# A change to a kernel

A Trainium2 kernel in raw Bass. Each change is traced through the code before it is run; then its result is given, and at the end why.

## The inputs

From the reference program:

~~~python
D_MODEL = 1024
BATCH = 1
SEQ = 256
DEPTH = 2
N_MEM = 256
EPS = 1e-6
NEG_INF = -1e30
Q_BLOCK = 128
DIFF_HEADS = 8
DIFF_QK_DIM = 64
DIFF_V_DIM = 2 * DIFF_QK_DIM
DIFF_QK_WIDTH = 2 * DIFF_HEADS * DIFF_QK_DIM
DIFF_WIDTH = DIFF_HEADS * DIFF_V_DIM
DIL_GROUPS = ((128, 1), (512, 4), (2048, 16))
N_DIL_GROUPS = len(DIL_GROUPS)
DIL_HEADS = 4
DIL_HEAD_DIM = 128
DIL_WIDTH = DIL_HEADS * DIL_HEAD_DIM
DIL_QKV_WIDTH = N_DIL_GROUPS * DIL_WIDTH
MEM_HEADS = 4
MEM_HEAD_DIM = 128
MEM_WIDTH = MEM_HEADS * MEM_HEAD_DIM
N_BRANCH = 3
REL_BUCKETS = 32
REL_MAX_DIST = 1024
N_BIAS_HEADS = DIFF_HEADS + N_DIL_GROUPS * DIL_HEADS
IN_SIZES = (DIFF_QK_WIDTH, DIFF_QK_WIDTH, DIFF_WIDTH, DIFF_WIDTH,
            DIL_QKV_WIDTH, DIL_QKV_WIDTH, DIL_QKV_WIDTH, DIL_WIDTH,
            MEM_WIDTH, MEM_WIDTH, N_BRANCH * D_MODEL)
N_IN = sum(IN_SIZES)
DEPTH_2 = 4
N_MIXERS = 3
HEAD_DIM = 64
RMS_EPS = 1e-6
SWA_Q_HEADS = D_MODEL // HEAD_DIM
SWA_KV_HEADS = SWA_Q_HEADS // 4
def setup_inputs(seed=0):
    out = dict(first_inputs(seed))
    for name, value in second_inputs(seed + 1).items():
        if name != "x":
            out[name + "_2"] = value
    return out
def setup_inputs(seed=0):
    import zlib
    import numpy as np
    out = dict(_drawn_inputs(seed))
    spreads = {}
    factors = {'g_norm': 3.313,
     'g_mem': 8.0,
     'swa_sinks_2': 8.0,
     'gla_b_gate_2': 5.036,
     'gla_head_norm_2': 5.271}
    for name, (base, spread) in spreads.items():
        noise = np.random.default_rng([zlib.crc32(name.encode()), seed]).standard_normal(out[name].shape)
        drawn = base * np.exp(spread * noise) if base else spread * noise
        out[name] = __import__('jax').numpy.asarray(drawn.astype(out[name].dtype))
    for name, factor in factors.items():
        out[name] = (out[name] * factor).astype(out[name].dtype)
    return out
~~~

## The kernel

This version passes the check below. Parts that the changes do not touch are left out, as marked.

~~~python
import math
from contextlib import ExitStack
import numpy as np
import concourse.bass as bass
from concourse import mybir
F32 = mybir.dt.float32
F32R = mybir.dt.float32r
ALU = mybir.AluOpType
ACT = mybir.ActivationFunctionType
AXX = mybir.AxisListType.X
P = 128
D = 1024
# ... lines 13 to 15 left out
EPS = 1e-6
# ... lines 17 to 20 left out
NSPL = 7
# ... lines 22 to 76 left out
    up = (j[:, None] <= j[None, :]).astype(np.float32)
# ... lines 78 to 88 left out
    def up(self, event, by=1):
        name = event[0]
        self.n[name] = self.n.get(name, 0) + by
        if self.real:
            assert self.value[event] == self.n[name], event
        else:
            assert event not in self.value, event
            self.value[event] = self.n[name]
        return self.handle(name), by
    def at(self, event):
        if self.real:
            return self.handle(event[0]), self.value[event]
        return self.handle(event[0]), 0
class Engine:
    def __init__(self, e):
        self.e, self.met = e, {}
    def wait_ge(self, sem, value):
        if self.e is not None and self.met.get(id(sem), 0) < value:
            self.met[id(sem)] = value
            self.e.wait_ge(sem, value)
    def then_inc(self, sem, by):
        return self
# ... lines 111 to 114 left out
    def activation(self, out, a, func, bias=0.0, scale=1.0, accum=None):
        return self.e.activation(out, a, func, bias=bias, scale=scale, accum_out=accum) if self.e else self
    def tensor_copy(self, out, a):
        return self.e.tensor_copy(out, a) if self.e else self
    def tensor_tensor(self, out, a, b, op):
        return self.e.tensor_tensor(out, a, b, op) if self.e else self
    def tensor_scalar(self, out, a, s1, s2, op0, op1=None):
        if not self.e:
            return self
        return self.e.tensor_scalar(out, a, s1, None, op0) if op1 is None else self.e.tensor_scalar(out, a, s1, s2, op0, op1)
    def scalar_tensor_tensor(self, out, a, s, b, op0, op1):
        return self.e.scalar_tensor_tensor(out=out, in0=a, scalar=s, in1=b, op0=op0, op1=op1) if self.e else self
    def tensor_reduce(self, out, a, op, negate=False):
        return self.e.tensor_reduce(out, a, AXX, op, negate=negate) if self.e else self
    def reciprocal(self, out, a):
        return self.e.reciprocal(out, a) if self.e else self
# ... lines 131 to 136 left out
        self.ps, self.S, self.W = ps, S, W
# ... lines 138 to 141 left out
        self.ps, self.S, self.W = s.ps[:, k, :], s.S[:, 520 * k:520 * k + 514], s.W[:, 768 * k:768 * k + 512]
# ... lines 143 to 145 left out
        self.hi, self.lo = hi, lo
        self.tok = [[[], []] for _ in range(8)]
        self.tok_hi = [[[], []] for _ in range(8)]
        self.free = [[] for _ in range(8)]
# ... lines 150 to 160 left out
        self.A, self.b0 = A, b0
        self.hi, self.lo = A.hi[:, b0:8, :], A.lo[:, b0:8, :]
# ... lines 163 to 182 left out
        self.i, self.r, self.ld, self.n, self.ada, self.ends, self.land = i, r, ld, n, ada, None, 0
class Memory:
    def __init__(self, nc, ctx, I, C, out):
        def sb(name, shape, dt=F32):
            return ctx.enter_context(nc.sbuf_tensor(name, shape, dt))
        self.I, self.C, self.out = I, C, out
        self.raw = sb("raw", [P, NRAW, 2, 512])
        self.whi = sb("whi", [P, NSPL, 2, 512], F32R)
        self.wlo = sb("wlo", [P, NSPL, 2, 512], F32R)
        self.X = sb("X", [P, 2, D])
# ... lines 193 to 209 left out
        self.S = [sb(f"S{j}", [P, 1040]) for j in range(2)]
        self.W = [sb(f"W{j}", [P, 1536]) for j in range(2)]
        self.GB = [ctx.enter_context(nc.psum_tensor(f"G{i}", [P, 512], F32)) for i in range(4)]
        self.AB = [ctx.enter_context(nc.psum_tensor(f"A{i}", [P, 2, 512], F32)) for i in range(2)]
        self.kvs = nc.dram_tensor("kv_scratch", (2, P, D), F32, kind="Internal").ap()
        self.mrows = nc.dram_tensor("mod_rows", (4, 64, P), F32, kind="Internal").ap()
        self.scratch = nc.dram_tensor("bias_scratch", (20, 64, 512), F32, kind="Internal").ap()
def cseg(w, r0, nk, segs):
    res, at = [], 0
    for c0, n in segs:
# ... lines 220 to 292 left out
def turning(key):
    name, last = key[0], key[-1]
# ... lines 295 to 320 left out
class Order:
    def __init__(self, M, tally, eng):
        self.M, self.e, self.at, self.up = M, Engine(eng), tally.at, tally.up
        self.HT, self.OT = TA(M.HTh, M.HTl), TA(M.OTh, M.OTl)
# ... lines 325 to 328 left out
        self.pfree, self.pbusy = [[] for _ in range(NB)], [False] * NB
        self.smn, self.nid = 0, 0
        self.pend, self.live, self.place, self.age = [], [None] * 2, list(self.slots), 0
        self.stream = weight_stream(M.I)
        self.piece, self.half, self.halves, self.adaq, self.held, self.steps = 0, 0, [], [], 0, 0
        self.raw_free, self.todo, self.freed, self.landed = [[] for _ in range(NRAW)], [], [-9] * NRAW, -9
        self.spl_free = [[] for _ in range(NSPL)]
        self.acc = None
        self.modq, self.mod_ev, self.deferred, self.scr, self.step = [], {}, [], [], None
        self.bias_free, self.bias_at = [[] for _ in range(6)], list(range(6))
        self.w16_free = []
        self.mkvb = []
        self.later, self.rests, self.early, self.soon, self.seats = [], [], None, [], False
        self.seat, self.clk, self.loose = None, {"PE": 0, "DVE": 0, "ACT": 0}, []
        self.afree, self.aheld, self.bclk = [[] for _ in range(4)], [False] * 4, [0] * 8
    def h_none(self, *a):
        pass
    h_load = h_memset = h_piece = h_split = h_rest = h_ada = h_ada_tr = h_ada_sum = h_ada_mod = h_mm = h_mm1 = h_none
# ... lines 347 to 353 stand in the diff
        return sem, self.nid
    def gbank(self):
        if self.seats:
            g = min((self.bclk[g], self.gage[g], g) for g in range(4) if not self.gheld[g])[2]
            self.gage[g], self.bclk[g] = max(self.gage) + 1, max(self.bclk[g], self.clk["PE"]) + 0.7
            return g
# ... lines 360 to 362 left out
    def smc(self, n):
        if self.smn % SM + n > SM:
            self.smn += SM - self.smn % SM
        a = self.smn % SM
        self.smn += n
        return self.M.sm[:, a:a + n]
    def blk(self, n):
        return Blk(self, n)
    def mk_blk(self, n):
        def fits():
            return any(not any(self.pbusy[k:k + n]) for k in range(NB - n + 1)) and (
                self.pbusy.count(False) >= n + 2 or not self.busy())
        if self.seats and self.busy() and not fits():
            self.advance(lambda: fits() or not self.busy())
        return Blk(self, n)
    def busy(self):
        return bool(self.pend) or bool(self.loose) or any(x is not None for x in self.live)
    def spend(self, engine, us, ready=0):
# ... lines 381 to 406 left out
    def advance(self, done=None):
        while done is None or not done():
# ... lines 409 to 444 left out
            at, _, engine, us, bank, u = min(can, key=lambda x: x[:2])
# ... lines 446 to 460 left out
    def heads(self, name, t, bias=False, **kw):
# ... lines 462 to 464 left out
        for kc in range(w):
# ... lines 466 to 551 left out
        p.ends = self.spend("ACT", 1.05, p.land)
# ... lines 553 to 560 left out
        done = ("ve_ada", p.ada)
# ... lines 562 to 575 left out
        for k, (_, n, _) in enumerate(self.halves):
# ... lines 577 to 601 left out
    def take(self, key, ahead=True):
        if ahead:
            self.refill()
        elif not self.halves:
            self.refill(1)
        k, n, lo = self.halves.pop(0)
        assert k == key, (k, key)
        for p in [p for p in self.todo if p.ada is None and p.n == n]:
            self.put(p)
        self.held += 1
        self.steps += 1
        return n, lo
    def give(self, n, used):
        self.held -= 1
        self.spl_free[n % NSPL] = [used]
    def ada_sums(self, age=6, least=1):
        while self.adaq and self.steps - self.adaq[0][4] >= age and self.gheld.count(False) > least:
            l, u, b, acc, _ = self.adaq.pop(0)
# ... lines 620 to 623 left out
            tot, added = self.smc(4), ("ac_ada", (l, u))
# ... lines 625 to 638 left out
        tr, have = self.new("pe_tr"), self.new("ac_tr")
# ... lines 640 to 649 left out
        b.tok = [self.load("POOL", f"mr{l}_{c}", b.a, src.unsqueeze(0).to_broadcast([P, D]), b.w + [self.mod_ev[l]])]
# ... lines 651 to 657 left out
        for _ in range(2):
# ... lines 659 to 700 left out
        done = self.new("ve_ev")
        self.spend("DVE", 0.7, self.spend("ACT", 0.62, self.clk["PE"]))
        self.h_silu(blk.a[:, g * 512:g * 512 + 512], ps[:, :], full, blk.w, self.new("ac_ev"), done)
        blk.tok = blk.tok + [done]
        return [done]
    def load(self, queue, name, dst, src, waits=()):
# ... lines 707 to 709 left out
    def mean(self, t, N):
        q, done = self.smc(1), self.new("ve_n")
        self.h_mean(q, N.n4[:, 2 * t:2 * t + 1], N.n4[:, 2 * t + 1:2 * t + 2], N.sq[t], done)
        return q, done
    def rstd(self, q, have, r=None):
        r = self.smc(1) if r is None else r
        done = self.new("po_r")
        self.h_pow(q, r, have, done)
        return r, done
    def square(self, N, t, u, src, ready, tmp):
        done = self.new("ac_sq")
# ... lines 721 to 726 left out
        c, done = slice(u * 512, u * 512 + 512), self.new("ve_n")
        self.h_xa(N.row[t].a[:, c], src, N.A.a[:, c], ready, N.A.tok + N.row[t].w, done)
        N.row[t].tok = N.row[t].tok + [done]
    def row_gain(self, name, src, queue="POOL"):
        b = self.mk_blk(4)
        b.tok = [self.load(queue, name, b.a, src.unsqueeze(0).to_broadcast([P, D]), b.w)]
        return b
    def rstd_of(self, ss, n, mult, ready):
        ms, r = self.smc(n), self.smc(n)
        mean, done = self.new("ve_n"), self.new("po_r")
# ... lines 737 to 739 left out
        g, tr = self.gbank(), self.new("pe_tr")
        self.h_tr(g, src, ready, self.gfree[g], tr)
        return g, tr
    def affine(self, t, c, g, tr, scol, bcol, ctok, hn=False):
        tmp, have = self.mk_blk(2), self.new("ac_tr" if c else "ve_tr")
# ... lines 745 to 747 left out
    def split_tr(self, t, c, g, dst, tmp, have, const=1.0):
        hi, lo = self.new("ac_tr"), self.new("ve_tr")
# ... lines 750 to 757 left out
    def to_T(self, src, ready, dst, scol=None, bcol=None, const=1.0, ctok=(), nk=8, hn=False):
# ... lines 759 to 791 left out
    def normed(self, N, factor=None):
# ... lines 793 to 822 left out
    def setup(self):
        M, I, C = self.M, self.M.I, self.M.C
# ... lines 825 to 907 left out
        for r, _ in u["bias"]:
# ... lines 909 to 1056 left out
        done = [self.new("ve_n"), self.new("ve_n")]
# ... lines 1058 to 1062 left out
        M, I, memb, b0, d0, self.trmem = self.M, self.M.I, self.memb, self.mk_blk(8), [], []
# ... lines 1064 to 1076 left out
        self.xtok = [[self.tx], [self.tx]]
# ... lines 1078 to 1083 left out
        N, d1 = Norm(self, self.gn), [None, None]
# ... lines 1085 to 1118 left out
    def layer1(self, l):
        M, I = self.M, self.M.I
        HT, OT, gemm = self.HT, self.OT, self.gemm
# ... lines 1122 to 1179 left out
        for hf in range(2):
            vb = self.mk_blk(4)
            gemm(HT, 0, ("diff", l, hf, 2), D, "TT", self.ev_copy(vb))
            gb = self.mk_blk(4)
# ... lines 1184 to 1198 left out
        def gate_of(i, u):
            gb = self.mk_blk(4)
# ... lines 1201 to 1208 left out
        def y_of(key, b0, K, u, gb, first):
            last = []
            def ev(g, ps, full):
# ... lines 1212 to 1216 left out
                added = None if first else self.new("ve_ev" if end else "po_ev")
# ... lines 1218 to 1226 left out
        for u in range(2):
            gb = gate_of(2, u)
# ... lines 1229 to 1231 left out
        for u in range(2):
            gb = gate_of(1, u)
# ... lines 1234 to 1239 left out
        N = Norm(self, self.row_gain("gn1", I["g_norm"][1]) if l == 0 else None)
        def resid(u):
            def ev(t, ps, full):
                read = self.residual(None, u, t, ps[:, :], full, N, l == 0 and u * t == 1)
# ... lines 1244 to 1257 left out
        last = self.apart(HT, ("wo", l, 1), resid(1))
# ... lines 1259 to 1262 left out
        gb = self.row_gain("gf", I["g_final"])
        N2 = self.modulated(0, 0)
        xg, by_gain = [self.mk_blk(4) for _ in range(2)], [[], []]
# ... lines 1266 to 1273 left out
        def both_norms(t):
            m, have = self.mean(t, N)
            q, sums, total = self.smc(2), self.new("ve_n"), self.new("ve_n")
            self.h_mean2(q, m, N2.n4[:, 2 * t:2 * t + 1], N2.n4[:, 2 * t + 1:2 * t + 2], N2.sq[t], have, sums, total)
            r2 = self.rstd(q[:, 1:2], total)
            r1[t] = self.rstd(m, have)
# ... lines 1280 to 1282 left out
        def make(t):
            part = then(t)
            r, tr = r1[t]
            for u in range(2):
                c, done = slice(u * 512, u * 512 + 512), self.new("ve_n")
                self.h_by(M.X[:, t, c], xg[t].a[:, c], r, [tr] + by_gain[t], done)
                self.xtok[t] = self.xtok[t] + [done]
            xg[t].release(self.xtok[t])
# ... lines 1291 to 1303 stand in the diff
        xs = self.M.X[:, t, u * 512:u * 512 + 512]
        if gb is None:
            self.h_addx(xs, ps, full, list(self.xtok[t]), added)
            read = added
        else:
            self.h_resid(xs, tmp, ps, gb.a[:, u * 512:u * 512 + 512], full, gb.tok, list(self.xtok[t]), read, added)
        N.nx[t].append(added)
        def sums():
            self.square(N, t, u, xs, added, tmp)
            if N.B is not None:
                self.times_gain(N, t, u, xs, added)
# ... lines 1315 to 1318 left out
        return [read]
    def swa_head(self, l):
        M, j = self.M, l // 3
# ... lines 1322 to 1327 left out
        def rope_bank(ps, t, blk, c0, nh, full):
            tmp = self.blk(2)
            read, done = self.new("ve_ev"), self.new("po_ev")
# ... lines 1331 to 1340 left out
        def ev_kv(t, ps, full):
            read, done = rope_bank(ps, t, kvb, t * 512, 4, full)
# ... lines 1343 to 1349 left out
    def sit(self, pairs, spare, three=True, slack=0.1):
# ... lines 1351 to 1365 left out
    def swa_layer(self, l):
# ... lines 1367 to 1374 left out
        for u in range(2):
# ... lines 1376 to 1379 left out
            def ev_q(t, ps, full, u=u, qt=qt, q=q, qT=qT):
                at = self.spend("DVE", 1.5, self.clk["PE"]) + 1.5
                read, done = rope_bank(ps, t, qt[t], 0, 8, full)
# ... lines 1383 to 1407 left out
        lo = self.new("ve_ev")
# ... lines 1409 to 1413 left out
        g, full = self.gbank(), self.new("pe_nar")
# ... lines 1415 to 1420 left out
    def gla_layer(self, l):
        M, V, R, st = self.M, [self.glaV, None], [None, None], {"n": [0, 0]}
# ... lines 1423 to 1427 left out
        aT, wg, bgt, tmp = self.mk_blk(1), self.mk_blk(2), self.mk_blk(2), self.mk_blk(4)
        tw = self.load("POOL", "wgu", wg.a[0:16, :], M.I["gla_w_gate_up_2"][0], wg.w)
        tb = self.load("POOL", "bgt", bgt.a, M.I["gla_b_gate_2"].to_broadcast([P, 512]), bgt.w)
        g, full = self.narrow()
        F = {"g": g, "full": full, "aT": aT, "wg": wg, "tw": tw, "bgt": bgt, "tb": tb, "la": la, "tmp": tmp}
        self.h_glaz(0, F)
        self.gfree[g] = [("ve_gla", 0)]
        def gate():
# ... lines 1436 to 1453 left out
        for h in range(4):
# ... lines 1455 to 1462 left out
            give = [keep[-1].release] if h > 1 else []
# ... lines 1464 to 1483 left out
        def end():
            self.rise()
            last = [x for t in range(2) for x in self.OT.tok[7][t]]
# ... lines 1487 to 1495 left out
        M, vb, st = self.M, [self.foxv, None], {"t": [], "n": [0, 0]}
# ... lines 1497 to 1500 left out
        g, full = self.narrow()
        F = {"g": g, "full": full, "zt": zt, "fb": fb, "tbf": tbf, "z8": z8, "cum": cb.a, "tcm": tcm}
# ... lines 1503 to 1518 left out
        done = []
# ... lines 1520 to 1553 left out
    def out_proj(self, l, end):
# ... lines 1555 to 1574 left out
        gb = self.mod_row(l, 16)
        N = self.modulated(l, 1)
        ws = {}
# ... lines 1578 to 1598 left out
        last = ([part(0, u, h) for u in range(2) for h in range(2)], [part(1, 0, 0)],
# ... lines 1600 to 1612 left out
    def ffn(self, l):
        M, OT = self.M, self.OT
# ... lines 1615 to 1634 left out
        for v in range(1, 11):
# ... lines 1636 to 1638 left out
            def ev(g, ps, full):
# ... lines 1640 to 1644 left out
                self.h_gu(1, ps[:, :], full, tmp, None, keep["g"], u, (b0, OT.waits(b0, 2)), hi, lo, v == 10)
# ... lines 1646 to 1650 left out
            if v == 6:
                gb = self.mod_row(l, 40)
# ... lines 1653 to 1663 left out
            if v == 8:
                N = self.modulated(l + 1, 0) if l < 3 else Norm(self, self.row_gain("fn", M.I["final_norm_2"]))
            if v < 10:
                down(v - 1)
        ws = {}
        def part(t, v, ns, late=False):
            def f():
# ... lines 1671 to 1680 left out
                def resid():
                    fr = self.residual(gb, ns[0], t, M.AB[t][:, ns[0], :], done, N, t == 1 and not late and l < 3)
                    self.slots[t].ps_free = fr if ns[0] == 0 else self.slots[t].ps_free + fr
                    if t and ns[0]:
                        gb.release(N.nx[0] + N.nx[1])
# ... lines 1686 to 1689 left out
            return f
        last = ([part(0, 8, (0, 1)), part(0, 9, (0, 1)), part(0, 10, (0,)), part(0, 10, (1,))],
                [part(1, 8, (0, 1)), part(1, 9, (0, 1))], [part(1, 10, (0,)), part(1, 10, (1,), l < 3)])
        if l < 3:
            head = (self.swa_head, self.gla_head, self.fox_head)[(l + 1) % 3](l + 1)
            self.turn(last, self.normed(N), head)
            return None
# ... lines 1697 to 1705 stand in the diff
    def run(self):
        M = self.M
        self.setup()
        for l in range(2):
            self.layer1(l)
        for l in range(4):
# ... lines 1712 to 1715 left out
        self.h_end(stored, self.scr)
class Apart:
    def __init__(self, o, A, key, evac):
        self.o, self.A, self.key, self.evac, self.steps, self.ns, self.g, self.ahead = o, A, key, evac, 4, [], None, True
# ... lines 1720 to 1730 left out
        n, lo = self.ns[i]
        done = (("pe_first", "pe_w")[t], n)
# ... lines 1733 to 1753 left out
        self.tok = []
    def release(self, toks):
        for j in range(self.k, self.k + self.n):
            self.o.pbusy[j] = False
            self.o.pfree[j] = list(toks)
class Norm:
    def __init__(self, o, A, B=None):
        self.n4, self.A, self.B, self.nx, self.sq, self.row = o.smc(4), A, B, [[], []], [[], []], [None, None]
# ... lines 1762 to 1764 left out
        self.S, self.W = a[:, 0:1024], a[:, 1024:2304]
        self.S_free = self.W_free = [x for r in o.bias_free for x in r]
class TensorE(Order):
    def three(self, o, a, w, start, stop):
        self.e.matmul(o, a[0], w[0], start, False)
        self.e.matmul(o, a[0], w[1], False, False)
        return self.e.matmul(o, a[1], w[0], False, stop)
    def h_mm(self, A, kb, s, lo, modes, gs, start, end, free, used, first):
        e, M = self.e, self.M
# ... lines 1774 to 1811 left out
        e, M = self.e, self.M
# ... lines 1813 to 1826 left out
    def h_ada_tr(self, g, b, acc, free, summed):
        e, M = self.e, self.M
        for t in free:
            e.wait_ge(*self.at(t))
        e.wait_ge(*self.at(acc))
# ... lines 1832 to 1836 left out
        e, M = self.e, self.M
# ... lines 1838 to 1843 left out
        e, M = self.e, self.M
# ... lines 1845 to 1850 left out
        e, M = self.e, self.M
# ... lines 1852 to 1859 left out
        e, M = self.e, self.M
# ... lines 1861 to 1867 left out
        e, M = self.e, self.M
# ... lines 1869 to 1872 left out
        e, M = self.e, self.M
# ... lines 1874 to 1877 left out
        e, M = self.e, self.M
# ... lines 1879 to 1886 left out
        e, M = self.e, self.M
# ... lines 1888 to 1894 left out
        e, M, HT = self.e, self.M, self.HT
# ... lines 1896 to 1899 left out
        for kc in range(8):
# ... lines 1901 to 1905 left out
        e, M = self.e, self.M
# ... lines 1907 to 1922 left out
        e, M = self.e, self.M
# ... lines 1924 to 1928 left out
    def h_down(self, b, s, lo, free, start, used):
        e, M, OT = self.e, self.M, self.OT
# ... lines 1931 to 1933 left out
        for t in range(2):
            a = (OT.hi[:, b, t * P:t * P + P], OT.lo[:, b, t * P:t * P + P])
            for n in range(2):
                mm = self.three(M.AB[t][:, n, :], a, (M.whi[:, s, n, :], M.wlo[:, s, n, :]), start, False)
        mm.then_inc(*self.up(used))
    def h_down1(self, t, ns, b, s, lo, end, done):
        e, M, OT = self.e, self.M, self.OT
        e.wait_ge(*self.at(lo))
        for x in OT.tok[b][t]:
            e.wait_ge(*self.at(x))
        a = (OT.hi[:, b, t * P:t * P + P], OT.lo[:, b, t * P:t * P + P])
# ... lines 1945 to 1950 stand in the diff
            b = u["b"]["lg", 0]
            lg = M.AB[b // 2 - 2]
            for x in u["q"].tok + u["k"].tok + self.bank_free(b) + self.bank_free(b + 1):
                e.wait_ge(*self.at(x))
            for t in range(2):
                for m in range(2):
                    c = j * 256 + t * P
# ... lines 1958 to 1981 left out
        e, M, sl, h, B = self.e, self.M, u["sl"], u["h"], u["B"]
# ... lines 1983 to 2008 left out
    def h_dil(self, u, what, kc):
        e, M, sl, hh, B = self.e, self.M, u["sl"], u["h"], u["B"]
        j = hh % 2
        W = sl.W[:, :].rearrange("p (n q) -> p n q", n=6)
# ... lines 2013 to 2040 left out
        e, M, sl, t = self.e, self.M, u["sl"], u["t"]
# ... lines 2042 to 2089 left out
        e, M, sl, h, t = self.e, self.M, u["sl"], u["h"], u["t"]
# ... lines 2091 to 2123 left out
        ps = self.bank_ps(b)
# ... lines 2125 to 2127 left out
class ScalarE(Order):
    def h_split(self, s, src, ld, free, hi):
# ... lines 2130 to 2133 left out
        e.activation(self.M.whi[:, s], src, ACT.Copy).then_inc(*self.up(hi))
    def h_copy(self, out, ps, full, free, done):
# ... lines 2136 to 2139 left out
        e.activation(out, ps, ACT.Copy).then_inc(*self.up(done))
    def h_silu(self, out, ps, full, free, tanh, done):
# ... lines 2142 to 2145 left out
        e.activation(out, ps, ACT.Tanh, scale=0.5).then_inc(*self.up(tanh))
    def h_tanh(self, out, ps, full, free, done):
# ... lines 2148 to 2151 left out
        e.activation(out, ps, ACT.Tanh, scale=0.5).then_inc(*self.up(done))
    def h_square(self, tmp, xs, added, out, done):
        e = self.e
        e.wait_ge(*self.at(added))
        for t in tmp.w:
            e.wait_ge(*self.at(t))
        e.activation(tmp.a, xs, ACT.Square, scale=1.0 / 32, accum=out).then_inc(*self.up(done))
    def h_cols(self, g, g2, vr, ab, ready, trs, tcols, tadb, th, tanh, tc8):
        e = self.e
        e.wait_ge(*self.at(tcols))
        e.activation(th, self.M.cols[:, COL["c"]:COL["c"] + 8], ACT.Tanh, scale=0.5).then_inc(*self.up(tanh))
# ... lines 2163 to 2166 left out
    def h_affine(self, g, tmp, c, hn, scol, bcol, tr, ctok, done):
# ... lines 2168 to 2172 left out
        for i in range(4):
            kc = i % 2 if hn else 4 * c + i
            a = e.activation(tmp.a[:, i * P:i * P + P], self.M.GB[g][:, i * P:i * P + P], ACT.Identity,
                             bias=0.0 if bcol is None else bcol[:, kc:kc + 1], scale=scol[:, kc:kc + 1])
        a.then_inc(*self.up(done))
    def h_split_tr(self, hi_ap, lo_ap, src, const, have, free, hi, lo):
# ... lines 2179 to 2182 left out
        e.activation(hi_ap, src, ACT.Copy, scale=1.0 if const is None else const).then_inc(*self.up(hi))
    def h_mod_T(self, g, b, l, free, ready, tr, have):
# ... lines 2185 to 2188 left out
        e.activation(b.a[0:64, 0:P], self.M.GB[g][0:64, 0:P], ACT.Copy).then_inc(*self.up(have))
    def h_kvT(self, g, t, kvb, ready, kT, free, tr, done):
# ... lines 2191 to 2193 left out
        e.activation(kT.a.rearrange("p (n c) -> p n c", n=4)[:, :, t * P:t * P + P],
                     self.M.GB[g][:, :].rearrange("p (n c) -> p n c", n=4), ACT.Copy).then_inc(*self.up(done))
    def h_qT(self, g, t, qt, ready, qT, free, tr, done):
        self.h_kvT(g, t, qt, ready, qT, free, tr, done)
    def h_w16(self, src, tl, hi, lo, prev):
# ... lines 2199 to 2202 left out
        e.activation(self.M.w16h, src, ACT.Copy).then_inc(*self.up(hi))
    def h_sel(self, b, tsel, done):
        self.e.wait_ge(*self.at(tsel))
        self.e.activation(self.M.sel[:, :], b.a[:, 0:16], ACT.Copy).then_inc(*self.up(done))
    def soft_log(self, tmp, ready, key):
        e = self.e
        e.wait_ge(*self.at(ready))
        e.activation(tmp, tmp, ACT.Exp, scale=-1.0).then_inc(*self.up(("ac_log", (key, 0))))
        e.wait_ge(*self.at(("ac_log", (key, 0))))
        e.activation(tmp, tmp, ACT.Ln, bias=1.0).then_inc(*self.up(("ac_log", (key, 1))))
# ... lines 2213 to 2216 left out
    def h_foxz(self, i, F):
        e, M = self.e, self.M
        if i == 1:
            self.soft_log(F["fb"].a[:, 64:96], ("ve_log", "fox"), "fox")
        elif i == 3:
            for t in [("pe_fox", 3)] + self.w16_free:
                e.wait_ge(*self.at(t))
            e.activation(M.w16[:, :], M.GB[F["g"]][:, 0:256], ACT.Copy).then_inc(*self.up(("ac_fox", 3)))
        elif i == 4:
            e.wait_ge(*self.at(("ve_fox", 4)))
            e.activation(M.w16[64:128, :], F["zt"].a[64:128, :], ACT.Copy).then_inc(*self.up(("ac_fox", 4)))
    def h_gu0(self, ps, tmp, act, full, free, tanh, gated, u):
# ... lines 2229 to 2232 left out
        e.activation(tmp.a[:, 0:256], ps[:, 0:256], ACT.Tanh, scale=0.5).then_inc(*self.up(tanh))
    def h_gu(self, part, ps, full, tmp, tanh, gated, u, dst, hi, lo, end):
        e, OT = self.e, self.OT
        if part == 0:
            e.wait_ge(*self.at(full))
            for t in tmp.w:
                e.wait_ge(*self.at(t))
            e.activation(tmp.a[:, 0:512], ps, ACT.Tanh, scale=0.5).then_inc(*self.up(tanh))
            return
        b0, free = dst
        e.wait_ge(*self.at(u))
        for t in free:
# ... lines 2245 to 2250 stand in the diff
            S4 = sl.S[:, 0:1024].rearrange("p (n k) -> p n k", n=4)
            e.wait_ge(*self.at(u.ev("ve", "max")))
            for n in range(4):
                ex = e.activation(S4[:, n, :], S4[:, n, :], ACT.Exp, bias=u["nm"][:, n:n + 1], accum=u["su"][:, n:n + 1])
            ex.then_inc(*self.up(u.ev("ac", "e")))
        elif what == "cp":
            for x in [u.ev("pe", "tr")] + sl.W_free:
                e.wait_ge(*self.at(x))
            e.activation(sl.W[:, 0:512], self.bank_ps(u["b"]["tr", 0]), ACT.Copy).then_inc(*self.up(u.ev("ac", "w")))
        elif what == "sq":
            e.wait_ge(*self.at(u.ev("pe", "pv")))
            for t in range(2):
                sq = e.activation(sl.W[:, 1024 + t * P:1024 + t * P + P], self.bank_ps(u["b"]["pv", 0])[:, t * P:t * P + P],
                                  ACT.Square, accum=u["ss"][:, t:t + 1])
            sq.then_inc(*self.up(u.ev("ac", "sq")))
    def h_mem(self, u, what):
        e, sl, h = self.e, u["sl"], u["h"]
        if what == "exp":
# ... lines 2269 to 2272 left out
            for t in range(2):
                ex = e.activation(S[:, t, :], p2[:, t, :], ACT.Exp, bias=u["nm2"][:, t:t + 1], scale=128 ** -0.5,
                                  accum=u["su"][:, t:t + 1])
            ex.then_inc(*self.up(u.ev("ac", "e")))
        elif what == "cp":
            for x in [u.ev("pe", "tr")] + sl.W_free:
                e.wait_ge(*self.at(x))
            e.activation(sl.W[:, 0:512], self.bank_ps(u["b"]["tr", 0]), ACT.Copy).then_inc(*self.up(u.ev("ac", "w")))
        elif what == "hi":
            self.round_head(u, h)
    def round_head(self, u, b):
# ... lines 2284 to 2286 left out
        e.activation(self.OT.hi[:, b, :], u["tmp"].a, ACT.Copy).then_inc(*self.up(u.ev("ac", "hi")))
    def h_dil(self, u, what, kc):
        e, sl = self.e, u["sl"]
        if what == "exp":
            e.wait_ge(*self.at(u.ev("ve", f"max{kc}")))
            e.activation(sl.S[:, 0:768], sl.S[:, 0:768], ACT.Exp, bias=u["nm"],
                         accum=u["su"]).then_inc(*self.up(u.ev("ac", f"e{kc}")))
        elif what == "cp":
# ... lines 2295 to 2298 left out
            W = sl.W[:, :].rearrange("p (n q) -> p n q", n=6)
            ps = self.bank_ps(u["b"]["tr", kc])[:, 0:(n1 - n0) * P].rearrange("p (n q) -> p n q", q=P)
            e.activation(W[:, n0:n1, t * P:t * P + P], ps, ACT.Copy).then_inc(*self.up(u.ev("ac", f"w{kc}")))
        elif what == "hi":
            self.round_head(u, 4 + u["h"])
    def h_ada_sum(self, g, b, summed, added, tot):
# ... lines 2305 to 2309 left out
        op.then_inc(*self.up(added))
    def h_identr(self, tid, done):
        self.e.wait_ge(*self.at(tid))
        self.e.activation(self.M.identr[:, :], self.M.ident[:, :], ACT.Copy).then_inc(*self.up(done))
    def h_mask(self, msk, tms, tmr, snk, neg, tsk, tng):
        if tmr[1] == 0:
            self.e.wait_ge(*self.at(tms))
            self.e.activation(self.M.maskr[:, :], msk, ACT.Copy).then_inc(*self.up(tmr))
    def h_four(self, u, what, kc):
        e, M, sl, t = self.e, self.M, u["sl"], u["t"]
        K = (t + 1) * P
        if what == "exp":
# ... lines 2322 to 2324 left out
            for i in range(4):
                ex = e.activation(sl.S[:, i * K:i * K + K], lg[:, i // 2, i % 2 * K:i % 2 * K + K], ACT.Exp,
                                  bias=u["nm"][:, i:i + 1], scale=0.125, accum=u["su"][:, i:i + 1])
# ... lines 2328 to 2330 left out
        elif what == "cp":
            for x in [u.ev("pe", f"tr{kc}")] + (sl.W_free if kc == 0 else []):
                e.wait_ge(*self.at(x))
            e.activation(sl.W[:, kc * 512:kc * 512 + 512], self.bank_ps(u["b"]["tr", kc]),
                         ACT.Copy).then_inc(*self.up(u.ev("ac", f"cp{kc}")))
    def h_bring(self, u, what):
# ... lines 2337 to 2340 left out
        if what == "cp":
            for x in [u.ev("pe", "tr")] + u["to"].w:
                e.wait_ge(*self.at(x))
            e.activation(u["to"].a.rearrange("p (n c) -> p n c", n=4)[:, :, t * P:t * P + P], src,
                         ACT.Copy).then_inc(*self.up(u.ev("ac", "cp")))
        else:
# ... lines 2347 to 2349 left out
            if u["scol"] is None:
                e.activation(ot, src, ACT.Copy).then_inc(*self.up(u.ev("ac", "hi")))
# ... lines 2352 to 2357 left out
    def h_gla(self, u, what):
# ... lines 2359 to 2364 left out
        elif what == "xc":
# ... lines 2366 to 2368 left out
            e.activation(u["hb"][3], self.bank_ps(u["b"]["x", 0])[:, 0:P], ACT.Copy,
                         scale=128 ** -0.5).then_inc(*self.up(u.ev("ac", "xc")))
    def h_fin(self, u, what):
# ... lines 2372 to 2375 left out
        for t in range(2):
            sq = e.activation(u["own"][:, t * 256:t * 256 + 256], self.bank_ps(u["b"]["pv", 0])[:, t * 256:t * 256 + 256], ACT.Square,
                              accum=u["ss"][:, t:t + 1])
        sq.then_inc(*self.up(u.ev("ac", "sq")))
class VectorE(Order):
# ... lines 2381 to 2384 left out
    def h_rest(self, s, src, hi, lo):
        e, M = self.e, self.M
        e.wait_ge(*self.at(hi))
        e.tensor_tensor(M.wlo[:, s], src, M.whi[:, s].bitcast(F32), ALU.subtract).then_inc(*self.up(lo))
# ... lines 2389 to 2405 left out
        e, M = self.e, self.M
# ... lines 2407 to 2448 left out
    def h_rows(self, out, src, r, other, op, waits, done):
        e = self.e
        for t in waits:
            e.wait_ge(*self.at(t))
        e.scalar_tensor_tensor(out, src, r, other, ALU.mult, op).then_inc(*self.up(done))
# ... lines 2454 to 2458 left out
        e, M = self.e, self.M
# ... lines 2460 to 2483 left out
        e, M = self.e, self.M
# ... lines 2485 to 2492 left out
        e, M = self.e, self.M
# ... lines 2494 to 2510 left out
    def h_addx(self, xs, ps, full, ready, added):
# ... lines 2512 to 2515 left out
        e.tensor_tensor(xs, ps, xs, ALU.add).then_inc(*self.up(added))
    def h_resid(self, xs, tmp, ps, gate, full, gtok, ready, gated, added):
# ... lines 2518 to 2521 left out
        e.tensor_tensor(tmp.a, ps, gate, ALU.mult).then_inc(*self.up(gated))
# ... lines 2523 to 2525 left out
        e.tensor_tensor(xs, xs, tmp.a, ALU.add).then_inc(*self.up(added))
    def h_amod(self, l, summed, done):
        e, M = self.e, self.M
# ... lines 2529 to 2535 left out
    def h_rope(self, ps, t, dst, nh, tmp, cb, full, trp, free, read, done):
# ... lines 2537 to 2548 left out
        e.tensor_tensor(m, x[:, :, ::-1, :], s, ALU.mult).then_inc(*self.up(read))
    def h_w16(self, src, tl, hi, lo, prev):
        e, M = self.e, self.M
# ... lines 2552 to 2559 left out
        e, M, la, tmp = self.e, self.M, F["la"], F["tmp"]
# ... lines 2561 to 2581 left out
        e, M = self.e, self.M
# ... lines 2583 to 2622 left out
    def h_gu(self, part, ps, full, tmp, tanh, gated, u, dst, hi, lo, end):
# ... lines 2624 to 2631 left out
        for t in tmp.w:
            e.wait_ge(*self.at(t))
        e.scalar_tensor_tensor(up, g, 0.5, ps, ALU.mult, ALU.mult).then_inc(*self.up(u))
        if end:
            b0 = dst[0]
            e.wait_ge(*self.at(hi))
# ... lines 2638 to 2643 stand in the diff
        if what == "max":
            (r, tb), lg = u["bias"][0], M.AB[u["b"]["lg", 0] // 2 - 2]
            for x in [u.ev("pe", "lg"), tb] + sl.S_free:
                e.wait_ge(*self.at(x))
            for t in range(2):
                bt = M.bias_t[:, r, 128 - 128 * t:384 - 128 * t].unsqueeze(1).to_broadcast([P, 2, 256])
# ... lines 2650 to 2654 left out
        elif what == "w":
            rc, r1 = u["rc"], u["r1"]
            e.wait_ge(*self.at(u.ev("ac", "e")))
            e.reciprocal(rc, u["su"]).then_inc(*self.up(self.link(u, 0)))
# ... lines 2659 to 2667 left out
        elif what == "oc":
            e.wait_ge(*self.at(u.ev("ac", "sq")))
# ... lines 2670 to 2684 left out
    def h_mem(self, u, what):
# ... lines 2686 to 2692 left out
        elif what == "w":
            S = sl.S[:, 0:512].rearrange("p (t k) -> p t k", t=2)
            e.wait_ge(*self.at(u.ev("ac", "e")))
            e.reciprocal(u["rc"], u["su"]).then_inc(*self.up(self.link(u, 1)))
# ... lines 2697 to 2704 left out
    def gated(self, u, gate, gtok):
# ... lines 2706 to 2708 left out
        e.tensor_tensor(tmp.a, self.bank_ps(u["b"]["pv", 0])[:, 0:256], gate, ALU.mult).then_inc(*self.up(u.ev("ve", "o")))
# ... lines 2710 to 2714 left out
    def h_dil(self, u, what, kc):
        e, M, sl, hh, B = self.e, self.M, u["sl"], u["h"], u["B"]
        if what == "max":
# ... lines 2718 to 2722 left out
            for gi in range(3):
                r, tb = u["bias"][gi]
                e.wait_ge(*self.at(tb))
# ... lines 2726 to 2730 left out
        elif what == "w":
            e.wait_ge(*self.at(u.ev("ac", f"e{kc}")))
            e.reciprocal(u["rc"], u["su"]).then_inc(*self.up(self.link(u, kc)))
# ... lines 2734 to 2743 left out
    def h_four(self, u, what, kc):
# ... lines 2745 to 2760 left out
        elif what == "norm":
# ... lines 2762 to 2765 left out
            e.reciprocal(u["rc"], u["su"]).then_inc(*self.up(self.link(u, 3)))
# ... lines 2767 to 2832 left out
class GpSimdE(Order):
# ... lines 2834 to 2865 left out
    def h_gu(self, part, ps, full, tmp, tanh, gated, u, dst, hi, lo, end):
# ... lines 2867 to 2874 left out
class SyncE(Order):
# ... lines 2876 to 2881 left out
    def h_piece(self, r, segs, i, free):
        for t in free:
            self.e.wait_ge(*self.at(t))
        for n, (at, width, src) in enumerate(segs):
            dst = self.M.raw[:, r].rearrange("p c n -> p (c n)") if at == "dn" else self.M.raw[:, r, :, at:at + width]
            self.e.dma_start(dst, src).then_inc(*self.up((f"raw{r}", (i, n)), 16))
    def h_end(self, stored, scr):
# ... lines 2889 to 2928 left out
~~~

## The check

Each version is built for the chip and then run in the instruction-level simulator with its race detector on. The run must end, and the outputs must be finite and agree with the reference within bounds. A version can fail by a data race, a semaphore race, a deadlock, NaN or inf, wrong values, a read of memory that it has not written, or a refusal by the build. The simulator fills memory that was never written with NaN and refuses most reads of bytes that still belong to an earlier tile. The race detector takes semaphore waits and drains, with what follows from them, as order. Queue order serves between TensorE's matmuls and transposes, except in the row-tile case below; on another engine it does not order a compute instruction's write after an earlier compute instruction's read, whatever the distance. It also counts as data races, when nothing orders them, two engines on one PSUM bank and 32-partition quadrant, reads included; two matmuls from different row tiles of one tiling mode into one bank and quadrant; and two Pool instructions in which different Q7 cores both read or both write the same 16 partitions, the cores being counted from each operand's start partition. A wait on an engine's compute instruction covers its earlier compute instructions. Most reads of SBUF or PSUM bytes last written under another tensor's name are refused, padding included.

## Change 1, to the kernel above

~~~diff
--- before.py
+++ after.py
@@ -347,7 +347,7 @@
     h_copy = h_silu = h_tanh = h_gate = h_square = h_rstd = h_mean = h_pow = h_rows = h_none
     h_tr = h_affine = h_split_tr = h_cols = h_lam = h_btab = h_bias = h_addx = h_resid = h_none
     h_mod_T = h_spread = h_mean2 = h_by = h_xa = h_gu0 = h_gu0_tr = h_amod = h_narrow = h_rope = h_kvT = h_none
-    h_gu = h_down = h_down1 = h_end = h_none
+    h_gu = h_down = h_down1 = h_down2 = h_last_part = h_last_bias = h_last_rows = h_end = h_none
     h_diff = h_mem = h_dil = h_four = h_bring = h_w16 = h_sel = h_foxz = h_gla = h_mask = h_identr = h_fin = h_glaz = h_none
     def new(self, sem):
         self.nid += 1
@@ -1291,13 +1291,28 @@
             return part
         self.turn(last.both(), make, head)
         gb.release(by_gain[1])
-    def final_norm(self, t, N, gb, dst):
-        r, tr = self.rstd(*self.mean(t, N))
-        ends = [self.new("ve_n"), self.new("ve_n")]
-        for u in range(2):
-            self.h_rows(dst(u), self.M.X[:, t, u * 512:u * 512 + 512], r, gb.a[:, u * 512:u * 512 + 512], ALU.mult,
-                        [tr] + N.nx[t] + N.sq[t] + gb.tok, ends[u])
-        return ends
+    def last_part(self, t, i, c0, n, gb, gain, yb, full, F):
+        tmp = self.mk_blk(2)
+        ps, xs = self.M.AB[t][:, c0 // 512, c0 % 512:c0 % 512 + n], self.M.X[:, t, c0:c0 + n]
+        read, added, sq, xg = self.new("ve_ev"), self.new("ve_ev"), self.new("ac_sq"), self.new("ve_n")
+        scratch = tmp.a[:, 0:n]
+        self.h_last_part(scratch, xs, ps, gb.a[:, c0:c0 + n], gain.a[:, c0:c0 + n], yb.a[:, t * D + c0:t * D + c0 + n],
+                         F["s"][:, i:i + 1], full, gb.tok, gain.tok, tmp.w + yb.w, list(self.xtok[t]), read, added, sq, xg)
+        F["tmp"].append((tmp, sq))
+        F["sq"].append(sq)
+        F["xg"].append(xg)
+        return [read]
+    def last_bias(self, F):
+        F["tb"] = self.new("ve_n")
+        self.h_last_bias(F["b"], F["s"], len(F["sq"]), F["sq"][-1], F["tb"])
+    def last_rows(self, t, yb, F):
+        root, hi, lo = self.new("ac_sq"), self.new("ac_ev"), self.new("ve_n")
+        n = len(F["sq"]) - 1
+        self.h_last_rows(yb.a[:, t * D:t * D + 512], yb.a[:, t * D + 512:t * D + D], F["s"][:, n:n + 1], F["b"], F["w"],
+                         F["sq"][-1], F["tb"], F["xg"][-1], root, [self.new("ve_n") for _ in range(5)], hi, lo)
+        for tmp, sq in F["tmp"]:
+            tmp.release([sq])
+        return hi, lo
     def residual(self, gb, u, t, ps, full, N, late=False):
         tmp = self.mk_blk(2)
         read, added = self.new("ve_ev"), self.new("ve_ev")
@@ -1697,9 +1712,24 @@
         yb = self.mk_blk(8)
         stored = []
         for t in range(2):
-            for f in last[0] if t == 0 else last[1] + last[2]:
+            F = dict(s=self.smc(4), b=self.smc(1), w=self.smc(6), tmp=[], sq=[], xg=[])
+            cuts = [(0, 512), (512, 512)] if t == 0 else [(0, 512), (512, 256), (768, 256)]
+            for f in (last[0] if t == 0 else last[1])[:2]:
                 f()
-            for u, d in enumerate(self.final_norm(t, N, N.A, lambda u: yb.a[:, t * D + u * 512:t * D + u * 512 + 512])):
+            for i, (c0, n) in enumerate(cuts):
+                if i == len(cuts) - 1:
+                    self.last_bias(F)
+                for kc in range(2):
+                    if (10, kc) not in ws:
+                        ws[(10, kc)] = self.take(("dn", l, 10))
+                    s, lo = ws[(10, kc)]
+                    done = ("pe_dn", (l, t, 10, c0, kc))
+                    self.h_down2(t, c0, n, 4 + kc, s % NSPL, lo, done)
+                    if t == 1 and i == 2:
+                        self.give(s, done)
+                        OT.free[4 + kc] = [done]
+                self.last_part(t, i, c0, n, gb, N.A, yb, done, F)
+            for u, d in enumerate(self.last_rows(t, yb, F)):
                 stored.append(self.load("SP", f"out{t}{u}", M.out[0][t * P:t * P + P, u * 512:u * 512 + 512],
                                         yb.a[:, t * D + u * 512:t * D + u * 512 + 512], [d]))
         return stored
@@ -1945,6 +1975,15 @@
         for n in ns:
             mm = self.three(M.AB[t][:, n, :], a, (M.whi[:, s, n, :], M.wlo[:, s, n, :]), False, end)
         mm.then_inc(*self.up(done))
+    def h_down2(self, t, c0, n, b, s, lo, done):
+        e, M, OT = self.e, self.M, self.OT
+        e.wait_ge(*self.at(lo))
+        for x in OT.tok[b][t]:
+            e.wait_ge(*self.at(x))
+        a = (OT.hi[:, b, t * P:t * P + P], OT.lo[:, b, t * P:t * P + P])
+        k, c = c0 // 512, c0 % 512
+        mm = self.three(M.AB[t][:, k, c:c + n], a, (M.whi[:, s, k, c:c + n], M.wlo[:, s, k, c:c + n]), False, b % 2 == 1)
+        mm.then_inc(*self.up(done))
     def h_diff(self, u, what):
         e, M, sl, j = self.e, self.M, u["sl"], u["h"] % 4
         if what == "lg":
@@ -2245,6 +2284,18 @@
             e.wait_ge(*self.at(t))
         e.activation(OT.hi[:, b0:b0 + 2, :].rearrange("p a c -> p (a c)"), tmp.a[:, 512:1024],
                      ACT.Copy).then_inc(*self.up(hi))
+    def h_last_part(self, tmp, xs, ps, gate, gain, y, acc, full, gtok, ntok, free, ready, read, added, sq, xg):
+        e = self.e
+        e.wait_ge(*self.at(added))
+        e.activation(tmp, xs, ACT.Square, scale=1.0 / 32, accum=acc).then_inc(*self.up(sq))
+    def h_last_rows(self, y0, y1, s, b, w, sq, tb, xg, root, steps, hi, lo):
+        e = self.e
+        e.wait_ge(*self.at(sq))
+        e.wait_ge(*self.at(tb))
+        e.activation(w[:, 0:1], s, ACT.Sqrt, bias=b, scale=1.0).then_inc(*self.up(root))
+        e.wait_ge(*self.at(xg))
+        e.wait_ge(*self.at(steps[4]))
+        e.activation(y0, y0, ACT.Copy, scale=w[:, 5:6]).then_inc(*self.up(hi))
     def h_diff(self, u, what):
         e, sl = self.e, u["sl"]
         if what == "exp":
@@ -2638,6 +2689,41 @@
             e.tensor_tensor(OT.lo[:, b0:b0 + 2, :].rearrange("p a c -> p (a c)"), up,
                             OT.hi[:, b0:b0 + 2, :].rearrange("p a c -> p (a c)").bitcast(F32),
                             ALU.subtract).then_inc(*self.up(lo))
+    def h_last_part(self, tmp, xs, ps, gate, gain, y, acc, full, gtok, ntok, free, ready, read, added, sq, xg):
+        e = self.e
+        e.wait_ge(*self.at(full))
+        for x in gtok + free:
+            e.wait_ge(*self.at(x))
+        e.tensor_tensor(tmp, ps, gate, ALU.mult).then_inc(*self.up(read))
+        e.wait_ge(*self.at(read))
+        for x in ready:
+            e.wait_ge(*self.at(x))
+        e.tensor_tensor(xs, xs, tmp, ALU.add).then_inc(*self.up(added))
+        e.wait_ge(*self.at(added))
+        for x in ntok:
+            e.wait_ge(*self.at(x))
+        e.tensor_tensor(y, xs, gain, ALU.mult).then_inc(*self.up(xg))
+    def h_last_bias(self, b, s, n, sq, done):
+        e = self.e
+        e.wait_ge(*self.at(sq))
+        e.tensor_scalar(b, s[:, 0:1], s[:, 1:2] if n == 2 else 0.0, EPS, ALU.add, ALU.add).then_inc(*self.up(done))
+    def h_last_rows(self, y0, y1, s, b, w, sq, tb, xg, root, steps, hi, lo):
+        e = self.e
+        e.wait_ge(*self.at(sq))
+        e.wait_ge(*self.at(tb))
+        e.tensor_scalar(w[:, 1:2], s, b, None, ALU.add).then_inc(*self.up(steps[0]))
+        e.wait_ge(*self.at(root))
+        e.reciprocal(w[:, 2:3], w[:, 0:1]).then_inc(*self.up(steps[1]))
+        e.wait_ge(*self.at(steps[0]))
+        e.wait_ge(*self.at(steps[1]))
+        e.scalar_tensor_tensor(w[:, 3:4], w[:, 2:3], w[:, 1:2], w[:, 2:3], ALU.mult, ALU.mult).then_inc(*self.up(steps[2]))
+        e.wait_ge(*self.at(steps[2]))
+        e.tensor_scalar(w[:, 4:5], w[:, 3:4], -0.5, 1.5, ALU.mult, ALU.add).then_inc(*self.up(steps[3]))
+        e.wait_ge(*self.at(steps[3]))
+        e.tensor_tensor(w[:, 5:6], w[:, 2:3], w[:, 4:5], ALU.mult).then_inc(*self.up(steps[4]))
+        e.wait_ge(*self.at(xg))
+        e.wait_ge(*self.at(steps[4]))
+        e.tensor_scalar(y1, y1, w[:, 5:6], None, ALU.mult).then_inc(*self.up(lo))
     def h_diff(self, u, what):
         e, M, sl, l, j = self.e, self.M, u["sl"], u["l"], u["h"] % 4
         S = sl.S[:, 0:1024].rearrange("p (m t k) -> p m t k", t=2, m=2)
~~~

### Trace

1. Hunks in order.
 - h_none list: adds `h_down2`, `h_last_part`, `h_last_bias`, `h_last_rows`.
 - Order: `final_norm` is replaced by `last_part`, `last_bias`, `last_rows`. They touch X, the `yb` block, `tmp` blocks, `smc` columns, and semaphores `ve_ev`, `ac_sq`, `ve_n`, `ac_ev`.
 - ffn tail: only the first two closures of `last[0]`/`last[1]` run. Row 10 is done by hand in column cuts, two for t=0 and three for t=1, on AB[t].
 - TensorE: `h_down2`, matmuls on AB[t][:, k, c:c+n].
 - ScalarE: Square with accumulator, Sqrt, Copy with a column scale.
 - VectorE: residual, gain product, bias sum, one Newton step, final scale.

2. Dispatch. Each engine runs the same Order code, and the handlers it lacks fall to `h_none`. TensorE defines `h_down2`; ScalarE and VectorE define the `h_last_*` handlers they need, while `h_last_bias` is VectorE only. Each event is raised once: `read`, `added`, `xg`, `tb`, `steps` and `lo` on VectorE; `sq`, `root` and `hi` on ScalarE. `steps` has five entries, and indices 0 to 4 are raised in that order. No event has two raisers.

3. Which weights and blocks. For t=0 the two closures run v=8 and v=9; the parts for v=10, `part(0, 10, (0,))` and `part(0, 10, (1,))`, are skipped by `[:2]`. For t=1, `last[1]` has exactly two closures and `last[2]` is dropped. `take` for ("dn", l, 10) happens at t=0, i=0, kc=0 then kc=1, cached in `ws[(10, kc)]`. They are given back at t=1, i=2, once per kc. Operand blocks are OT 4 and 5; the v-to-block rule is in lines left out, so that number is not settled here.

4. `h_down2` addresses. t=0: (0,512) gives k=0, c=0; (512,512) gives k=1, c=0. t=1: (0,512) gives k=0, c=0; (512,256) gives k=1, c=0; (768,256) gives k=1, c=256. `self.M.AB[t][:, c0 // 512, c0 % 512:c0 % 512 + n]` in `last_part` names the same columns. `start` is False throughout, so nothing clears accumulated bits; the stop flag goes on kc=1. AB is declared `[P, 2, 512]` in fp32, so each k is one 2 KiB bank of 512 words. Cuts 1 and 2 of t=1 therefore lie in one bank, AB[1][:, 1].

5. Does anything order TensorE's cut 2 after VectorE's read of cut 1? Sequence for t=1:
 - TensorE: cut 1 kc=0, cut 1 kc=1 (raises ("pe_dn", (l,1,10,512,1))), cut 2 kc=0, cut 2 kc=1.
 - VectorE for cut 1: `e.wait_ge(*self.at(full))` on that event, then `e.tensor_tensor(tmp, ps, gate, ALU.mult)`, which reads AB[1][:, 1, 0:256] on all 128 partitions and raises `read`.
 - TensorE for cut 2: its only waits are `e.wait_ge(*self.at(lo))` and the loop over `OT.tok[b][t]`. Both were met before cut 0. `last_part` returns `[read]`, but the caller `self.last_part(t, i, c0, n, gb, N.A, yb, done, F)` discards it, and `h_down2` has no argument for a free list.
 The host-side `last_bias` call between them emits one VectorE instruction and no TensorE wait. The `take` branch is skipped because ws is filled. So TensorE's three matmuls into AB[1][:, 1, 256:512] are unordered with VectorE's read of AB[1][:, 1, 0:256]. Disjoint columns do not help: the Trainium skill's PSUM page says two engines on one bank and quadrant collide whether the bytes are shared or not. The check counts that as a data race. This is a finding.

6. The same question for the other pairs. t=0 cut 1 writes bank k=1 of AB[0] while VectorE reads k=0: different banks. t=1 closures v=8 and v=9 write AB[1] while VectorE reads AB[0]: different tensors. t=1 cut 1 writes k=1 while cut 0 is read from k=0: different banks. Only the split of 512 into two 256 halves makes the collision.

7. Residual and square chain. VectorE waits `full`, `gtok + free` with `free = tmp.w + yb.w`, writes tmp, waits `read`, waits `ready`, writes xs, waits `added`, then writes y. ScalarE waits `added`, so the add has finished reading tmp before Square overwrites it. ScalarE and VectorE both only read xs afterwards. The accumulator column `F["s"][:, i:i+1]` is distinct per cut: two of four used for t=0, three for t=1.

8. `last_bias`. At t=0, i=1, `len(F["sq"])` is 1, so b = s0 + 0 + EPS. At t=1, i=2, it is 2, so b = s0 + s1 + EPS. The wait is on `F["sq"][-1]`, the last earlier square; ScalarE's earlier instructions are covered by it. Nothing unwritten is read.

9. `last_rows`. n is 1 for t=0 and 2 for t=1, so s is the last accumulator. ScalarE writes w0 = sqrt(s + b) after `sq` and `tb`. VectorE writes w1 = s + b, w2 = 1/w0 after `root`, w3 = w2·w1·w2, w4 = 1.5 − 0.5·w3, w5 = w2·w4. Each step has its wait. The value is a Newton-refined rsqrt of mean + EPS, since Square is scaled by 1/32 over 1024 columns. The final in-place scales of y0 on ScalarE and y1 on VectorE wait `xg[-1]` and `steps[4]`; for t=1 the earlier `xg` events precede it on the same queue. No cycle: ScalarE raises `root` before it waits for `steps[4]`.

10. Legality and space. Pointer scalars are fp32 [P,1] in SBUF; the VectorE gate multiply has one PSUM input; Sqrt is a supported function. Copy with a column scale fits the stated `func(scale * in + bias)` with pointer scale, though Copy's operand handling in the builder is not printed. `mk_blk(2)` is taken twice, then three times beside `yb`; the pool size is in lines left out. The stores wait `hi` and `lo` respectively, matching the two halves.

11. Weighing. Arithmetic, waits on SBUF and event counts close as far as printed. Step 5 does not: VectorE's read of AB[1] bank 1 and TensorE's writes of the second 256 columns share bank and quadrants, with no semaphore between, and a detector based on order meets it on any timing. The residual doubts are the hidden pool size and builder rules, which would come earlier but have no printed evidence. The forecast is a data race of the PSUM-bank kind.

Verdict before the run: it fails with a data race (chance of passing: 4 in 100).

### Result

The version failed with a data race.

~~~text
PsumBankConflict: PSUM bank conflict (core 0): DVE READ(A1) and the earlier PE WRITE(A1) both use PSUM bank 7, partitions 0-31, and nothing orders them: the earlier instruction is PE instruction #13006 and engine DVE is only synchronized with PE instructions through #13000.
Prior Instruction I-14598 :  PE Matmult out=[dt.float32@A1_set+768:[[1024, 128], [1, 256]]] in=[dt.float32r@whi_set+2816:[[7168, 128], [1, 256]], dt.float32r@OTl_set+1408:[[2048, 128], [1, 128]]] start_tensor_calc=False stop_tensor_calc=True tile_size=(128, 128) tile_position=(0, 0)  update:S[s_pe_dn]++1
Current Instruction I-22464 : DVE TensorTensor wait:S[s_pe_dn]>=56 out=[dt.float32@pool_set+10240:[[11264, 128], [1, 256]]] in=[dt.float32@A1_set+512:[[1024, 128], [1, 256]], dt.float32@pool_set+512:[[11264, 128], [1, 256]]] op=AluOpType.mult  update:S[s_ve_ev]++1
~~~

## Trying a fix

Step 5 found it. PE #13006, six matmuls after #13000, ends cut 2 at A1+768; DVE's gate multiply reads A1+512, bank 7, having waited only for `s_pe_dn`>=56, cut 1's count. The discarded `[read]` must reach `h_down2`, which must wait on it when `c0 % 512` is nonzero.

~~~diff
--- before.py
+++ after.py
@@ -1714,4 +1714,5 @@
         for t in range(2):
             F = dict(s=self.smc(4), b=self.smc(1), w=self.smc(6), tmp=[], sq=[], xg=[])
+            read = []
             cuts = [(0, 512), (512, 512)] if t == 0 else [(0, 512), (512, 256), (768, 256)]
             for f in (last[0] if t == 0 else last[1])[:2]:
@@ -1725,9 +1726,9 @@
                     s, lo = ws[(10, kc)]
                     done = ("pe_dn", (l, t, 10, c0, kc))
-                    self.h_down2(t, c0, n, 4 + kc, s % NSPL, lo, done)
+                    self.h_down2(t, c0, n, 4 + kc, s % NSPL, lo, read if c0 % 512 else [], done)
                     if t == 1 and i == 2:
                         self.give(s, done)
                         OT.free[4 + kc] = [done]
-                self.last_part(t, i, c0, n, gb, N.A, yb, done, F)
+                read = self.last_part(t, i, c0, n, gb, N.A, yb, done, F)
             for u, d in enumerate(self.last_rows(t, yb, F)):
                 stored.append(self.load("SP", f"out{t}{u}", M.out[0][t * P:t * P + P, u * 512:u * 512 + 512],
@@ -1976,7 +1977,9 @@
             mm = self.three(M.AB[t][:, n, :], a, (M.whi[:, s, n, :], M.wlo[:, s, n, :]), False, end)
         mm.then_inc(*self.up(done))
-    def h_down2(self, t, c0, n, b, s, lo, done):
+    def h_down2(self, t, c0, n, b, s, lo, free, done):
         e, M, OT = self.e, self.M, self.OT
         e.wait_ge(*self.at(lo))
+        for x in free:
+            e.wait_ge(*self.at(x))
         for x in OT.tok[b][t]:
             e.wait_ge(*self.at(x))
~~~

TensorE now starts cut 2 only after VectorE's multiply of cut 1 has completed, so both orders in the bank are fixed: cut 1's count before the read, the read before cut 2. No cycle arises, because that read needs nothing from cut 2. No tile, event or increment is added. What remains is a second fault in code the run had not reached, such as the scalar column reuse or the square-root chain. Chance of passing: 86 in 100.

The patched version passed the check.

The run confirms that waiting for the read of cut 1 clears the reported conflict and that no second fault follows in the check; the patched version was not run on a chip. The patch cures the fault and keeps all three cuts. It gives up the overlap of cut 2's matmuls with that read, which the shared bank never allowed. The try's "having waited only for" is too narrow: the multiply also waits `gtok + free`. No other printed cut shares a bank.

## Why change 1 failed

The deciding rule is in the Trainium skill's PSUM page and in the check alike: accesses by two engines to one bank and quadrant must be ordered, disjoint columns included.

Before the change each part of row 10 that stood alone covered a whole bank, as in `part(0, 10, (0,))` and `part(0, 10, (1,))`, so the matmuls of the next part did not write the bank being read. On a chip the overlap would raise PSUM_COLLISION, and colliding reads mostly return wrong data (not run).

The trace in hindsight. The forecast was right, for the right cause. Step 5 decided it, and step 6 holds: the patch orders only the cut at 768, and the other cuts pass on their separate banks. One count in step 5 is false: the matmuls into AB[1][:, 1, 256:512] are six, one `three` call for each of the two kc, not three; the finding does not depend on it. Steps 3 and 10 left the block numbers 4 and 5 and the pool size to left-out lines, and the builder's handling of Copy with a column scale to code that is not printed. The patched version keeps all of these, the third `tmp` block at t == 1 included, and passes the check, which settles them for the build and the simulator.

To carry over. When a matmul's output is cut finer so that readers can start early, check whether two cuts share a 2 KiB PSUM bank and a 32-partition quadrant and, if so, whether a wait, direct or through other waits, orders the later cut's matmuls and the earlier cut's read.
